# A change to a kernel

A Trainium2 kernel in raw Bass. Each change is traced through the code before it is run; then its result is given, and at the end why.

## The inputs

From the reference program:

~~~python
D_MODEL = 1024
BATCH = 1
SEQ = 256
DEPTH = 2
MOBA_HEADS = 8
HEAD_DIM = D_MODEL // MOBA_HEADS
ROT_DIM = HEAD_DIM // 4
ROPE_THETA = 500000.0
MOBA_BLOCK = 256
MOBA_TOPK = 3
MOBA_Q_CHUNK = 32
DSA_HEADS = 8
DSA_KV_HEADS = 2
DSA_TOPK_MAX = 256
DSA_Q_CHUNK = 128
IDX_HEADS = 8
IDX_DIM = 64
IDX_ROT_DIM = IDX_DIM // 4
D_FF = -(-8 * D_MODEL // (3 * 256)) * 256
MOBA_W = MOBA_HEADS * HEAD_DIM
DSA_QW = DSA_HEADS * HEAD_DIM
DSA_KVW = DSA_KV_HEADS * HEAD_DIM
IDX_QW = IDX_HEADS * IDX_DIM
IN_SIZES = (MOBA_W, MOBA_W, MOBA_W, DSA_QW, DSA_KVW, DSA_KVW, IDX_QW, IDX_DIM, IDX_HEADS, D_MODEL, D_MODEL)
N_IN = 3 * MOBA_W + DSA_QW + 2 * DSA_KVW + IDX_QW + IDX_DIM + IDX_HEADS + 2 * D_MODEL
N_MOD = 6
NORM_EPS = 1e-6
NEG_INF = -1e30
kernel_name = "hybrid_moba_dsa_gated_block"
_drawn_inputs = setup_inputs
def setup_inputs(seed: int = 0) -> dict:
    key = jax.random.key(seed)
    ks = jax.random.split(key, 16)
    f32 = jnp.float32
    x = jax.random.normal(ks[0], (BATCH, SEQ, D_MODEL), f32)
    c = jax.random.normal(ks[1], (BATCH, D_MODEL), f32)
    offset = jax.random.randint(ks[2], (BATCH, 1), 0, 4096, dtype=jnp.int32)
    positions = (offset + jnp.arange(SEQ, dtype=jnp.int32)[None, :]).astype(jnp.int32)
    def nrm(k, shape, fan_in):
        return jax.random.normal(k, shape, f32) * (fan_in ** -0.5)
    def gain(k):
        return 1.0 + 0.05 * jax.random.normal(k, (DEPTH, D_MODEL), f32)
    return {
        "x": x,
        "c": c,
        "positions": positions,
        "w_ada": nrm(ks[3], (DEPTH, D_MODEL, N_MOD * D_MODEL), D_MODEL),
        "b_ada": 0.01 * jax.random.normal(ks[4], (DEPTH, N_MOD * D_MODEL), f32),
        "g_pre_mix": gain(ks[5]),
        "g_post_mix": gain(ks[6]),
        "w_in": nrm(ks[7], (DEPTH, D_MODEL, N_IN), D_MODEL),
        "w_out": nrm(ks[8], (DEPTH, D_MODEL, D_MODEL), D_MODEL),
        "g_pre_ffn": gain(ks[9]),
        "g_post_ffn": gain(ks[10]),
        "w_gate": nrm(ks[11], (DEPTH, D_MODEL, D_FF), D_MODEL),
        "w_up": nrm(ks[12], (DEPTH, D_MODEL, D_FF), D_MODEL),
        "w_down": nrm(ks[13], (DEPTH, D_FF, D_MODEL), D_FF),
    }
def setup_inputs(seed=0):
    import zlib
    import numpy as np
    out = dict(_drawn_inputs(seed))
    spreads = {}
    factors = {}
    for name, (base, spread) in spreads.items():
        noise = np.random.default_rng([zlib.crc32(name.encode()), seed]).standard_normal(out[name].shape)
        drawn = base * np.exp(spread * noise) if base else spread * noise
        out[name] = __import__('jax').numpy.asarray(drawn.astype(out[name].dtype))
    for name, factor in factors.items():
        out[name] = (out[name] * factor).astype(out[name].dtype)
    return out
~~~

## The kernel

This version passes the check below. Parts that the changes do not touch are left out, as marked.

~~~python
from contextlib import ExitStack
import numpy as np
import concourse.bass as bass
from concourse import mybir
P = 128
D = 1024
SEQ = 256
DEPTH = 2
TT = SEQ // P
KT = D // P
DH = 128
HALF = DH // 4 // 2
# ... lines 13 to 15 left out
N_TOP = SEQ // 4
# ... lines 17 to 32 left out
FFN_UNIT = OUT_UNIT + KT // 2
UNITS = FFN_UNIT + 3 * N_FF
RAW, RING = 3, 5
# ... lines 36 to 44 stand in the diff
I32 = mybir.dt.int32
ALU = mybir.AluOpType
ACT = mybir.ActivationFunctionType
SH1, SC1, GT1, SH2, SC2, GT2 = range(6)
# ... lines 49 to 58 left out
def two_pi_parts():
    rest, parts = 2 * np.pi, []
    for low in (9, 21, 33, 45):
        part = np.floor(rest * 2.0 ** low) / 2.0 ** low
        parts.append(float(part))
        rest -= part
# ... lines 65 to 70 left out
SPLITS = {2: [u + RING for u in (0, 1, 2)], 3: [u + RING for u in (3, 4)]} \
    | {s: [u + RING for u in chunk_units(0, s - 1)] for s in range(4, N_CHUNK + 1)} \
    | {N_CHUNK + 1: [OUT_UNIT + RING], N_CHUNK + 2: [OUT_UNIT + 1 + RING]}
MADE = [p for l in range(DEPTH) for p in (
    (l, GT1), (l, SC2), (l, SH2), (l, GT2), (l + 1, SC1), (l + 1, SH1))][:PARTS * DEPTH - 2]
# ... lines 76 to 83 left out
    if l + 1 < DEPTH:
        return (0, 2, 3, 3, 3, 3, 3, 3, 2, 2, 0), (4, 8)
    return (1, 1, 1, 1, 1, 1, 1, 1, 0, 0, 0), (9,)
# ... lines 87 to 94 stand in the diff
def squares(n, half=1):
    return n + 1 if n < TT else TT + 2 * (n - TT) + half + 1
def last_norm(n):
# ... lines 98 to 104 stand in the diff
        def sem(name):
            return ctx.enter_context(nc.semaphore(name))
        ps = ctx.enter_context(nc.psum_tensor("ps", [P, 8, 512], F32))
        QKT, SCO, PTB, OUT = 4, 5, 6, 7
# ... lines 109 to 111 left out
        w_hi = sb("w_hi", [P, RING, UNIT], F32R)
        w_lo = sb("w_lo", [P, RING, UNIT], F32R)
        ada = sb("ada", [P, ADA_RING, PIECE])
        x = sb("x", [P, TT, D])
        t_hi = sb("t_hi", [P, KT, SEQ], F32R)
        t_lo = sb("t_lo", [P, KT, SEQ], F32R)
        m_hi = sb("m_hi", [P, 2, 2, SEQ], F32R)
        m_lo = sb("m_lo", [P, 2, 2, SEQ], F32R)
        mixed = sb("mixed", [P, TT, D])
        wide_t = sb("wide_t", [P, 4, D])
        scale_t, shift_t, gate_t, acc = (wide_t[:, i, :] for i in range(4))
        tables = (gate_t, scale_t, shift_t)
        pj = sb("pj", [P, 3, TT, 512])
        hbuf = pj[:, :, :, :].rearrange("p b t n -> p b (t n)")
        junk = hbuf[:, 2, :]
# ... lines 127 to 130 left out
        c_rows = region[:, :]
# ... lines 132 to 134 left out
        qkT = sb("qkT", [P, 512])
# ... lines 136 to 140 left out
        score = sb("score", [P, 3 * P])
        keep = sb("keep", [P, 3 * P])
        ffn_m = sb("ffn_m", [P, TT, 256])
        rope_a, rope_b = ffn_m[:, 0, :], ffn_m[:, 1, :]
        const = sb("const", [P, N_CONST])
        ident = const[:, 0:P]
        causal = const[:, P:4 * P]
        inv_freq = const[:, 4 * P:4 * P + HALF]
        ones = sb("ones", [P, P])
        pos = sb("pos", [P, TT], I32)
        cT = sb("cT", [P, KT])
        cs = sb("cs", [P, KT])
        cols = sb("cols", [P, 3, KT])
# ... lines 154 to 156 left out
        ang = sb("ang", [P, 7, TT, HALF])
# ... lines 158 to 164 left out
        ssq = sb("ssq", [P, TT, 2])
        rstd = sb("rstd", [P, TT])
        rms = sb("rms", [P, TT, 2])
# ... lines 168 to 173 stand in the diff
        s_c = sem("c_landed")
        s_const = sem("const_landed")
        s_x = sem("x_landed")
        s_raw = [sem(f"raw_landed{i}") for i in range(RAW)]
# ... lines 178 to 184 stand in the diff
        s_shift = sem("shift_table")
        s_reduced = sem("modulation_reduced")
        s_ang = sem("angles")
# ... lines 188 to 195 left out
        s_cs = sem("silu_c")
        s_sin = sem("sines")
# ... lines 198 to 229 left out
        s_turn = sem("act_turned")
        s_y = sem("sublayer_out")
        s_up = sem("up_projected")
# ... lines 233 to 239 stand in the diff
        s_first_h = sem("first_h_made")
# ... lines 241 to 248 stand in the diff
            return 2 * t + c + 1 if c < 2 else 2 * c + t + 1
        def turn_no(kind, i):
            return {"h1": -4, "mix": 0, "h2": 4, "m": 8}[kind] + i + 1
# ... lines 252 to 255 left out
        def vhead(c, b=0):
            dsa, h = HEAD_CHUNKS[c - FIRST_HEAD]
            return ATTENDED.index((dsa, h + b))
# ... lines 259 to 270 left out
        def wait_multiplied(eng, U):
            l, u = U // UNITS, U % UNITS
            if u in used_units[l]:
                eng.wait_ge(s_used, l * N_USED + used_units[l].index(u) + 1)
# ... lines 275 to 281 left out
            else:
                j = [up_unit(j) + 1 for j in range(N_FF)].index(u)
                eng.wait_ge(s_up, 2 * (l * N_FF + j) + 2)
        block = ctx.enter_context(nc.Block())
        @block.sync
        def _(sp):
            pieces = [0]
            def load_unit(l, u):
# ... lines 290 to 292 left out
                if U >= RAW:
                    sp.wait_ge(s_lo, U - RAW + 1)
                n = unit_cols(U // UNITS, U % UNITS)
                sp.dma_start(raw[:, U % RAW, 0:n], w_stream[U // UNITS, U % UNITS, :, 0:n]).then_inc(s_raw[U % RAW], 16)
            def load_pieces(count):
                for _ in range(count):
                    n = pieces[0]
                    l, part = MADE[n // KT]
                    dst, landed, _ = piece_at(n)
                    if n >= ADA_RING:
                        sp.wait_ge(s_adause, n - ADA_RING + 1)
# ... lines 304 to 323 stand in the diff
                        load_unit(l, u)
                    load_pieces(sum(mix_pieces(l, 1)))
                for s in range(2, N_CHUNK + 3):
# ... lines 327 to 340 left out
            for t in range(TT):
                for i in range(2):
                    sp.wait_ge(s_final, 2 * t + i + 1)
                    sp.dma_start(out[t, :, 512 * i:512 * i + 512],
                                 x[:, t, 512 * i:512 * i + 512]).then_inc(s_out, 16)
            sp.wait_ge(s_out, 2 * 16 * TT)
        @block.gpsimd
        def _(pool):
            links = [0]
            def link(ins):
                ins.then_inc(s_pool, 1)
                links[0] += 1
                pool.wait_ge(s_pool, links[0])
            zeroed = [0]
            def seed(buf, l, part, landed):
# ... lines 356 to 358 left out
                pool.dma_start(buf[0:1, :], b_ada[l:l + 1, part * D:(part + 1) * D]).then_inc(landed, 16)
            def reduce(n, i):
                pool.wait_ge(s_adause, KT * (n + 1))
                nc.gpsimd.partition_all_reduce(acc[:, :], tables[i][:, :], P, bass.bass_isa.ReduceOp.add).then_inc(s_reduced, 1)
                pool.wait_ge(s_reduced, n + 1)
            def finish(n, i, l, which):
                reduce(n, i)
                pool.dma_start(tables[i][:, :], gains[which, l:l + 1, :].broadcast_to([P, D])).then_inc(s_gain, 16)
# ... lines 367 to 370 left out
            pool.wait_ge(s_const, 32)
            link(nc.gpsimd.tensor_copy(posf[:, :], pos[:, :]))
            th, turns, r, quarter, high, low, part = (ang[:, i] for i in range(7))
            for t in range(TT):
                ins = nc.gpsimd.tensor_scalar(th[:, t, :], inv_freq, posf[:, t:t + 1], None, ALU.mult)
            link(ins)
            link(nc.gpsimd.tensor_scalar(turns, th, 1.0 / (2 * np.pi), ROUND, ALU.mult, ALU.add))
            link(nc.gpsimd.tensor_scalar(turns, turns, -ROUND, None, ALU.add))
            link(nc.gpsimd.tensor_scalar(high, turns, ROUND * 2.0 ** 11, None, ALU.add))
            link(nc.gpsimd.tensor_scalar(high, high, -ROUND * 2.0 ** 11, None, ALU.add))
            link(nc.gpsimd.tensor_tensor(low, turns, high, ALU.subtract))
            parts = two_pi_parts()
            for which, i in ((high, 0), (low, 0), (high, 1), (low, 1), (high, 2), (low, 2), (high, 3)):
                link(nc.gpsimd.tensor_scalar(part, which, parts[i], None, ALU.mult))
                link(nc.gpsimd.tensor_tensor(r, th if which is high and i == 0 else r, part, ALU.subtract))
            link(nc.gpsimd.tensor_scalar(r, r, PI_IN, -PI_IN, ALU.min, ALU.max))
            link(nc.gpsimd.tensor_scalar(quarter, r, np.pi / 2, None, ALU.add))
            link(nc.gpsimd.tensor_scalar(turns, quarter, np.pi, -2 * np.pi, ALU.is_gt, ALU.mult))
            link(nc.gpsimd.tensor_tensor(quarter, quarter, turns, ALU.add))
            nc.gpsimd.tensor_scalar(quarter, quarter, PI_IN, -PI_IN, ALU.min, ALU.max).then_inc(s_ang, 1)
            pool.wait_ge(s_sin, 1)
            sine, cosine = ang[:, 4], ang[:, 5]
            for w, c_t, s_t, step in ((HALF, cos_t, sin_t, 1), (IHALF, icos_t, isin_t, HALF // IHALF)):
                for i in range(2):
                    nc.gpsimd.tensor_copy(c_t[:, :, i * w:(i + 1) * w], cosine[:, :, ::step])
# ... lines 396 to 402 stand in the diff
                if l:
                    pool.wait_ge(s_xup, xup_no(l - 1, False, 1))
# ... lines 405 to 417 left out
                if more:
                    pool.wait_ge(s_h, 8 * l + 4)
                    seed(scale_t, l + 1, SC1, s_bias[1])
                    seed(shift_t, l + 1, SH1, s_bias[2])
# ... lines 422 to 428 left out
        def _(act):
            def split_hi(l, u):
                U = l * UNITS + u
                if U >= DEPTH * UNITS:
                    return
                n = unit_cols(U // UNITS, U % UNITS)
                act.wait_ge(s_raw[U % RAW], 16 * (U // RAW + 1))
                if U >= RING:
                    wait_multiplied(act, U - RING)
                nc.scalar.activation(w_hi[:, U % RING, 0:n], raw[:, U % RAW, 0:n], ACT.Copy).then_inc(s_hi, 1)
            def copy_chunk(l, c, t):
# ... lines 440 to 443 left out
                if c == 0:
                    nc.scalar.activation(kiw[:, t, :], src[:, 0:SMALL], ACT.Copy)
                    nc.scalar.activation(pj[:, 1, t, 0:HALF_QI], src[:, SMALL:FIRST_COLS[0]], ACT.Copy).then_inc(s_pj, 1)
                    return
                dst = pj[:, c % 3, t, :]
                if c == 1:
                    nc.scalar.activation(dst[:, HALF_QI:2 * HALF_QI], src[:, 0:HALF_QI], ACT.Copy).then_inc(s_pj, 1)
# ... lines 451 to 457 left out
                if c == 2:
                    nc.scalar.activation(dst[:, 0:256], src[:, 0:256], ACT.Copy)
                    nc.scalar.activation(vb[:, t, :], src[:, 256:512], ACT.Copy).then_inc(s_pj, 1)
                elif not is_pair(c):
                    nc.scalar.activation(dst[:, 0:384], src[:, 0:384], ACT.Copy)
                    nc.scalar.activation(dst[:, 384:512], src[:, 384:512], ACT.Tanh, scale=0.5).then_inc(s_pj, 1)
                else:
# ... lines 465 to 467 left out
                    nc.scalar.activation(d[:, :, 1, :], q[:, :, 1, :], ACT.Tanh, scale=0.5).then_inc(s_pj, 1)
# ... lines 469 to 479 left out
            def copy_probT(l, v):
# ... lines 481 to 485 left out
                nc.scalar.activation(probT, ps[:, PTB, 0:3 * P], ACT.Copy).then_inc(s_pT, 1)
            def copy_qkT(l, c):
                act.wait_ge(s_qT, l * N_QT + c - 1)
                if c == 2:
                    nc.scalar.activation(kbT[:, :], ps[:, QKT, :], ACT.Copy).then_inc(s_qkT, 1)
# ... lines 491 to 493 left out
                nc.scalar.activation(qkT[:, :], ps[:, QKT, :], ACT.Copy).then_inc(s_qkT, 1)
            def copy_index(l):
                act.wait_ge(s_iT, l * 3 + 1)
                nc.scalar.activation(kiT[:, :], ps[:, OUT, 0:SEQ], ACT.Copy).then_inc(s_iqk, 1)
                for i, bank in enumerate((QKT, PTB)):
                    act.wait_ge(s_iT, l * 3 + 2 + i)
                    nc.scalar.activation(region[:, 512 * i:512 * i + 512], ps[:, bank, :], ACT.Copy).then_inc(s_iqk, 1)
# ... lines 501 to 507 left out
            def act_hi(l, kind, i, dst, src):
                act.wait_ge(s_turn, l * N_TURN + turn_no(kind, i))
                nc.scalar.activation(dst, src, ACT.Copy).then_inc(s_act_hi, 1)
# ... lines 511 to 514 left out
            def h_rest(l, kind):
                for i in range(2):
                    act.wait_ge(s_taken, 4 * l + (2 if kind == "h2" else 0) + i - 1)
                    nc.scalar.activation(t_lo[:, 4 * i:4 * i + 4, 0:P], ps[:, PTB + i, :].rearrange("p (k n) -> p k n", k=4),
                                         ACT.Copy).then_inc(s_act_lo, 1)
# ... lines 520 to 526 left out
            def sum_squares(n):
# ... lines 528 to 534 left out
                if l < 0:
                    nc.scalar.activation(ps[:, 0:2, :].rearrange("p b n -> p (b n)"), x[:, t, :], ACT.Square,
                                         scale=(2.0 * D) ** -0.5, accum_out=ssq[:, t, 0:1]).then_inc(s_sq, 1)
                    return
                for half in range(2):
# ... lines 540 to 544 left out
                    nc.scalar.activation(junk[:, cols], ps[:, 2 * t + half, :] if of == "y" else x[:, t, cols], ACT.Square,
                                         scale=float(D) ** -0.5, accum_out=ssq[:, t, half:half + 1]).then_inc(s_sq, 1)
# ... lines 547 to 549 left out
            def call_root(count):
# ... lines 551 to 554 left out
                nc.scalar.activation(called[:, :], ones[:, 0:1], ACT.Sqrt).then_inc(s_called, 1)
            def border(l, mid):
                to, kind = (l, "h2") if mid else (l + 1, "h1")
                own = [n for n, norm in enumerate(NORMS) if norm[:2] == (l, mid)]
                for n in own:
                    if l >= 0 and NORMS[n][2:] == ("x", 1):
                        h_hi(to, kind, 0)
                        h_rest(to, kind)
                    sum_squares(n)
# ... lines 564 to 569 stand in the diff
                nc.scalar.activation(ffn_m[:, k % 2, :], ps[:, QKT + k % 4, 0:SEQ], ACT.Identity,
# ... lines 571 to 591 stand in the diff
                copy_chunk(l, 0, 0)
                if l:
                    for u in range(RAW, RING):
                        split_hi(l, u)
                copy_chunk(l, 1, 0)
                for s in range(2, N_CHUNK + 3):
# ... lines 598 to 603 left out
                    for u in SPLITS[s][:-1]:
                        split_hi(l, u)
                    if is_head(s - 2):
                        softmax_exp(l, vhead(s - 2))
                    if s == N_CHUNK + 1:
                        split_hi(l, SPLITS[s][-1])
# ... lines 610 to 632 left out
                for j in range(N_FF):
# ... lines 634 to 638 left out
                    for t in range(TT):
# ... lines 640 to 646 left out
                        nc.scalar.activation(ffn_s[:, t, :], ps[:, QKT + t, 0:256], ACT.Silu).then_inc(s_silu, 1)
# ... lines 648 to 658 left out
        def _(dve):
            links = [0]
            def link(ins):
                ins.then_inc(s_dve, 1)
                links[0] += 1
                dve.wait_ge(s_dve, links[0])
            def split_lo(l, u):
                U = l * UNITS + u
                if U >= DEPTH * UNITS:
                    return
                n = unit_cols(U // UNITS, U % UNITS)
                dve.wait_ge(s_hi, U + 1)
                nc.vector.tensor_tensor(w_lo[:, U % RING, 0:n], raw[:, U % RAW, 0:n],
                                        w_hi[:, U % RING, 0:n].bitcast(F32), ALU.subtract).then_inc(s_lo, 1)
            pieces = [0]
            def add_pieces(many):
                for _ in range(many):
                    m = pieces[0]
                    k, part = m % KT, m // KT
                    buf = tables[part % 3]
                    if k == 0:
                        dve.wait_ge(s_bias[part % 3], 16 * (part // 3 + 1))
# ... lines 681 to 684 left out
                    nc.vector.scalar_tensor_tensor(out=buf[:, :], in0=src, scalar=cs[:, k:k + 1],
                                                   in1=buf[:, :], op0=ALU.mult, op1=ALU.add).then_inc(s_adause, 1)
                    pieces[0] += 1
            def first_rms():
# ... lines 689 to 694 left out
                for t, (u, y, e, sq) in enumerate(tiles):
                    linked(t, nc.vector.tensor_scalar(u, sq, EPS / 2, None, ALU.add))
                for t, (u, y, e, sq) in enumerate(tiles):
                    dve.wait_ge(s_dve, done[t])
                    linked(t, nc.vector.tensor_scalar(y.bitcast(I32), u.bitcast(I32), -0.5, RSQRT_BITS, ALU.mult, ALU.add))
                for step in range(NEWTON):
                    for t, (u, y, e, sq) in enumerate(tiles):
                        dve.wait_ge(s_dve, done[t])
                        linked(t, nc.vector.scalar_tensor_tensor(out=e, in0=y, scalar=u, in1=y, op0=ALU.mult, op1=ALU.mult))
                    for t, (u, y, e, sq) in enumerate(tiles):
                        dve.wait_ge(s_dve, done[t])
                        ins = nc.vector.scalar_tensor_tensor(out=y, in0=e, scalar=1.5, in1=y, op0=ALU.subtract, op1=ALU.mult)
                        if step < NEWTON - 1:
                            linked(t, ins)
# ... lines 709 to 719 stand in the diff
                nc.vector.tensor_scalar(first_scale[:, k:k + 1], ps[:, QKT + k % 4, SEQ:SEQ + 1], cols[:, 1, k:k + 1],
                                        cols[:, 0, k:k + 1], ALU.add, ALU.mult)
                dve.wait_ge(s_first_sh, k + 1)
                nc.vector.tensor_tensor(first_shift[:, 1, k:k + 1], first_shift[:, 0, k:k + 1], cols[:, 2, k:k + 1],
                                        ALU.add).then_inc(s_first_cols, 1)
            def first_lo(k):
                dve.wait_ge(s_first_hi, k + 1)
                nc.vector.tensor_tensor(t_lo[:, k, :], ffn_m[:, k % 2, :], t_hi[:, k, :].bitcast(F32),
                                        ALU.subtract).then_inc(s_first_lo, 1)
            def make_table(n):
                table, extra = ((gate_t, 0.0), (scale_t, 1.0))[(n - 1) % 2]
                dve.wait_ge(s_gain, 16 * n)
                nc.vector.scalar_tensor_tensor(out=table[:, :], in0=acc[:, :], scalar=extra, in1=table[:, :],
                                               op0=ALU.add, op1=ALU.mult).then_inc(s_table, 1)
            def rotate(src, dst, heads, width, cos, sin, done):
# ... lines 735 to 737 left out
                for t in range(TT):
                    cb = cos[:, t:t + 1, :].broadcast_to([P, heads, width])
                    sn = sin[:, t:t + 1, :].broadcast_to([P, heads, width])
                    nc.vector.tensor_tensor(a[:, t], src[:, t], cb, ALU.mult)
                    ins = nc.vector.tensor_tensor(b[:, t], src[:, t], sn, ALU.mult)
                link(ins)
                for t in range(TT):
# ... lines 745 to 749 left out
                    ins = nc.vector.tensor_tensor(x2, a1[:, :, half:], b1[:, :, 0:half], ALU.add)
# ... lines 751 to 786 left out
            def gate_head(l, c, b):
# ... lines 788 to 796 left out
                for t in range(TT):
                    dst = gtmp[:, t, :] if merge else mixed[:, t, cols]
                    ins = nc.vector.scalar_tensor_tensor(out=dst, in0=ps[:, OUT, t * P:(t + 1) * P],
                                                         scalar=rinv[:, t:t + 1], in1=gates[:, t, :],
                                                         op0=ALU.mult, op1=ALU.mult)
                if merge:
                    link(ins)
                    ins = nc.vector.tensor_tensor(mixed[:, :, cols], mixed[:, :, cols], gtmp, ALU.add)
                ins.then_inc(s_gated, 1)
                dve.wait_ge(s_gated, l * HEADS + v + 1)
            def add_index(l, i):
                dve.wait_ge(s_relu, 4 * l + i + 1)
                for b in range(2):
                    for t, cols in enumerate((slice(0, P), slice(P, 3 * P))):
                        first = i == 0 and b == 0
                        ins = nc.vector.scalar_tensor_tensor(
# ... lines 813 to 828 left out
            def act_lo(l, kind, i, dst, src, hi):
                dve.wait_ge(s_act_hi, l * N_SPLIT + turn_no(kind, i))
# ... lines 831 to 842 left out
            def scaled(l, mid, t):
                dve.wait_ge(s_xup, xup_no(l, mid, t))
                for half in range(2):
                    cols = slice(512 * half, 512 * half + 512)
                    nc.vector.tensor_tensor(hbuf[:, t, cols], x[:, t, cols], scale_t[:, cols], ALU.mult).then_inc(s_dve, 1)
# ... lines 848 to 851 left out
            def normed(l, mid, t):
                inverse_root(NORMS.index((l, mid, "x", t)))
                wait_rstd(dve, NORMS.index((l, mid, "x", t)))
                dve.wait_ge(s_dve, made[t])
                for i in range(2):
                    cols = slice(512 * i, 512 * i + 512)
                    shift = shift_t[:, cols]
                    nc.vector.scalar_tensor_tensor(out=hbuf[:, t, cols], in0=hbuf[:, t, cols],
                                                   scalar=rstd[:, t:t + 1], in1=shift,
                                                   op0=ALU.mult, op1=ALU.add).then_inc(s_h, 1)
                    if i == 0 and t == 0:
                        first_half(NORMS.index((l, mid, "y", 1)))
            def first_half(n):
                t = NORMS[n][3]
                dve.wait_ge(s_sq, squares(n, 0))
                nc.vector.tensor_scalar(base[:, t:t + 1], ssq[:, t, 0:1], EPS, None, ALU.add).then_inc(s_base, 1)
            def negated_squares(n):
# ... lines 869 to 871 left out
                nc.vector.tensor_scalar(rms[:, t, 0:1], ssq[:, t, 1:2], base[:, t:t + 1], -ROOT_K, ALU.add,
                                        ALU.mult).then_inc(s_dve, 1)
# ... lines 874 to 882 left out
            def corrected(t):
# ... lines 884 to 886 left out
                nc.vector.scalar_tensor_tensor(out=y, in0=e, scalar=1.875, in1=y, op0=ALU.add, op1=ALU.mult).then_inc(s_rstd, 1)
            def gated(l, mid, t):
# ... lines 889 to 896 left out
                for half in range(2):
                    cols = slice(512 * half, 512 * half + 512)
                    dve.wait_ge(s_sq, squares(n, half))
                    nc.vector.tensor_tensor(hbuf[:, t, cols], ps[:, 2 * t + half, :], gate_t[:, cols],
                                            ALU.mult).then_inc(s_dve, 1)
# ... lines 902 to 919 left out
            def added(l, mid, t):
                wait_rstd(dve, NORMS.index((l, mid, "y", t)))
                dve.wait_ge(s_dve, made[t])
                if not mid and l + 1 == DEPTH:
                    for i in range(2):
                        cols = slice(512 * i, 512 * i + 512)
                        nc.vector.scalar_tensor_tensor(out=x[:, t, cols], in0=hbuf[:, t, cols], scalar=rstd[:, t:t + 1],
                                                       in1=x[:, t, cols], op0=ALU.mult, op1=ALU.add).then_inc(s_final, 1)
                    return
                for i in range(2):
                    cols = slice(512 * i, 512 * i + 512)
                    nc.vector.scalar_tensor_tensor(out=x[:, t, cols], in0=hbuf[:, t, cols], scalar=rstd[:, t:t + 1],
                                                   in1=x[:, t, cols], op0=ALU.mult, op1=ALU.add).then_inc(s_xup, 1)
            made = [0, 0]
            def border(l, mid):
                to, kind = (l, "h2") if mid else (l + 1, "h1")
# ... lines 936 to 945 left out
                if more:
                    scaled(l, mid, 1)
# ... lines 948 to 953 stand in the diff
                                           ssq[:, 1, 0:1]).then_inc(s_sq, 1)
            dve.wait_ge(s_sq, TT)
            first_rms()
            wait_rstd(dve, 1)
            nc.vector.tensor_scalar(hbuf[:, 1, :], x[:, 1, :], rstd[:, 1:2], None, ALU.mult).then_inc(s_xn, 1)
# ... lines 959 to 974 stand in the diff
                        split_lo(l, u)
                    add_pieces(sum(mix_pieces(l, 1)))
                for s in range(2, N_CHUNK + 1):
# ... lines 978 to 987 left out
                    for u in SPLITS[s][:-1]:
                        split_lo(l, u)
# ... lines 990 to 1018 left out
                for j in range(N_FF):
# ... lines 1020 to 1026 left out
                    for t in range(TT):
# ... lines 1028 to 1033 left out
                        nc.vector.tensor_tensor(ffn_m[:, t, :], ffn_s[:, t, :], ps[:, QKT + t, 256:512],
                                                ALU.mult).then_inc(s_m, 1)
# ... lines 1036 to 1049 left out
        def _(pe):
# ... lines 1051 to 1054 left out
            def hi_then_lo(l, kind, t, dst, cols, unit):
                for part in ("hi", "lo"):
                    for k in range(KT):
                        U, a = l * UNITS + unit(k), (k % 4) * cols
                        if k % 4 == 0:
                            if part == "hi":
                                pe.wait_ge(s_act_hi, l * N_SPLIT + turn_no(kind, 2 * t + k // 4))
                                if t == 0:
                                    pe.wait_ge(s_lo, U + 1)
                            else:
                                pe.wait_ge(s_act_lo, l * N_SPLIT + turn_no(kind, 2 * t + k // 4))
# ... lines 1066 to 1078 left out
            def project(l, c, t, between=None):
                units = chunk_units(l, c)
                cols = FIRST_COLS[c] if c < 2 else 512
                bank = (c % 2) + 2 * t
# ... lines 1083 to 1088 left out
                if c == 0:
                    hi_then_lo(l, "h1", t, ps[:, bank, 0:cols], cols, lambda k: units[k // 4]).then_inc(s_mm, 1)
# ... lines 1091 to 1119 left out
            def turn(dst, blocks, signal):
                for i, blk in enumerate(blocks):
                    ins = nc.tensor.transpose(dst[:, i * P:(i + 1) * P], blk, ident)
                ins.then_inc(signal, 1)
            def turn_h(l, kind, t):
                for i in range(2):
                    pe.wait_ge(s_h, 8 * l - (4 if kind == "h1" else 0) + 2 * t + i + 1)
                    if t:
                        pe.wait_ge(s_act_lo, l * N_SPLIT + turn_no(kind, i))
# ... lines 1129 to 1158 left out
            def scores(l, c, b):
# ... lines 1160 to 1171 left out
                nc.tensor.matmul(ps[:, SCO, P:3 * P], q[:, P:SEQ], k, start=True, stop=True).then_inc(s_sco, 1)
            def turn_prob(l, v):
# ... lines 1174 to 1179 left out
                turn(ps[:, PTB, :], [prob[:, i * P:(i + 1) * P] for i in range(3)], s_prT)
# ... lines 1181 to 1190 left out
                nc.tensor.matmul(ps[:, OUT, P:2 * P], probT[:, P:2 * P], val[:, 0, :], start=True, stop=False)
                nc.tensor.matmul(ps[:, OUT, P:2 * P], probT[:, 2 * P:3 * P], val[:, 1, :],
                                 start=False, stop=True).then_inc(s_av, 1)
# ... lines 1194 to 1210 stand in the diff
                per = KT // len(units)
                u = units[k // per]
                pe.wait_ge(s_lo, u + 1)
                pe.wait_ge(s_first_lo, k + 1)
                a = (k % per) * cols
                ins = product(ps[:, c + 2 * t, 0:cols], t_hi[:, k, t * P:(t + 1) * P], t_lo[:, k, t * P:(t + 1) * P],
                              w_hi[:, u % RING, a:a + cols], w_lo[:, u % RING, a:a + cols], k == 0, k == KT - 1)
                if k == KT - 1:
                    ins.then_inc(s_mm, 1)
                elif t == 1 and k == per - 1:
                    ins.then_inc(s_used, 1)
            def first_products(k, chunks):
                for t in range(TT):
                    for c in chunks:
                        first_product(c, t, k)
            def first_phase():
                pe.wait_ge(s_ones, 1)
                fill(2, ones[:, :], ones[:, :], P, FIRST_FILL[0])
                pe.wait_ge(s_c_row, 16)
                for half in range(2):
                    ins = nc.tensor.matmul(ps[:, PTB + half, :], ones[0:1, :], c_rows[0:1, 512 * half:512 * half + 512],
# ... lines 1232 to 1259 stand in the diff
                    pe.wait_ge(s_qkT, l * N_QT + N_QT - 1 + i)
                if i:
                    pe.wait_ge(s_act_lo, l * N_SPLIT + turn_no("mix", i - 1))
                turn(ps[:, QKT, :],
                     [mixed[:, t, (2 * i + k) * P:(2 * i + k + 1) * P] for k in range(2) for t in range(TT)], s_turn)
# ... lines 1265 to 1269 left out
            def up(l, j, t, between=None):
                if j == 0:
                    ins = hi_then_lo(l, "h2", t, ps[:, QKT + t, :], 512, lambda k: up_unit(0) + k // 4)
# ... lines 1273 to 1297 left out
            for l in range(DEPTH):
# ... lines 1299 to 1344 left out
                fill(SCO, t_hi[:, 0, 0:P], t_hi[:, 0:2, :], 2 * SEQ, MIXER_FILL)
                turn_h(l, "h2", 0)
                fill(SCO, m_hi[:, 0, 0, 0:P], m_hi[:, 0, :, :], 2 * SEQ, TURN_FILL)
# ... lines 1348 to 1358 left out
                    if j < N_FF - 1:
                        down_chunk(l, j - 1, 1)
# ... lines 1361 to 1367 stand in the diff
    w_in, w_out, w_gate, w_up, w_down = map(f, (w_in, w_out, w_gate, w_up, w_down))
    sizes = (D, D, D, D, KV_HEADS * DH, KV_HEADS * DH, IH * IDH, IDH, IH, D, D)
    qa, ka, va, qb, kb, vb, qi, ki, wi, ga, gb, end = np.concatenate([[0], np.cumsum(sizes)])
# ... lines 1371 to 1375 left out
    stream = np.zeros((DEPTH, UNITS, P, UNIT), np.float32)
    for l in range(DEPTH):
        def put(u, rows):
            k = rows.shape[0] // P
            flat = rows.reshape(k, P, -1).transpose(1, 0, 2).reshape(P, -1)
            stream[l, u, :, :flat.shape[1]] = flat
        for n in range(N_CHUNK):
            units = chunk_units(l, n)
            rows = D // len(units)
# ... lines 1385 to 1388 left out
        for j in range(N_FF):
            both = np.concatenate([w_gate[l][:, 256 * j:256 * j + 256], w_up[l][:, 256 * j:256 * j + 256]], axis=1)
            for i in range(2):
                put(up_unit(j) + i, both[i * 512:(i + 1) * 512])
# ... lines 1393 to 1401 stand in the diff
    const[:, P:2 * P] = np.where(past, 0.0, NEG)
    const[:, 3 * P:4 * P] = np.where(past, 0.0, NEG)
    const[:, 4 * P:] = (THETA ** (-np.arange(HALF) / HALF)).astype(np.float32)
    return {
        "x_in": f(x).reshape(TT, P, D).transpose(1, 0, 2),
        "c_in": f(c).reshape(KT, P).T,
        "pos_in": f(positions).reshape(TT, P).T,
# ... lines 1409 to 1415 stand in the diff
        "w_stream": stream,
    }
def kernel(**inputs):
# ... lines 1419 to 1421 left out
    arrays = {k: np.ascontiguousarray(v) for k, v in laid_out(**inputs).items()}
    args = [nc.dram_tensor(n, arrays[n].shape, mybir.dt.from_np(arrays[n].dtype), kind="ExternalInput").ap() for n in _INS]
    out = nc.dram_tensor("out", (TT, P, D), F32, kind="ExternalOutput").ap()
    hybrid_decoder_trunk(nc, *args, out)
    r = run_bass_kernel_spmd(nc, [arrays], core_ids=[0])
    return r.results[0]["out"].reshape(1, SEQ, D)
~~~

## The check

Each version is built for the chip and then run in the instruction-level simulator with its race detector on. The run must end, and the outputs must be finite and agree with the reference within bounds. A version can fail by a data race, a semaphore race, a deadlock, NaN or inf, wrong values, a read of memory that it has not written, or a refusal by the build. The simulator fills memory that was never written with NaN and refuses most reads of bytes that still belong to an earlier tile.

## Change 1, to the kernel above

~~~diff
--- before.py
+++ after.py
@@ -36,9 +36,11 @@
 PIECE = 1024
 PARTS = 6
 ADA_RING = 2
-FIRST_RING = 3
-FIRST_ORDER = ((0, False), (0, True), (1, False), (2, False), (1, True), (3, False), (2, True), (4, False),
-               (5, False), (6, False), (3, True), (7, False), (4, True))
+PAIRS = KT // 2
+FIRST_ORDER = (("scale", 0), ("unit", 0), ("shift", 0), ("shift", 1), ("unit", 1),
+               ("scale", 1), ("shift", 2), ("shift", 3), ("unit", 2),
+               ("scale", 2), ("shift", 4), ("shift", 5), ("scale", 3), ("shift", 6), ("shift", 7),
+               ("unit", 3), ("unit", 4))
 N_CONST = P + 3 * P + HALF
 F32 = mybir.dt.float32
 F32R = mybir.dt.float32r
@@ -87,8 +89,7 @@
 def up_splits(j):
     ahead = [OUT_UNIT + 2 + RING, OUT_UNIT + 3 + RING] if j == 0 else [down_unit(j - 2) + RING] if j > 1 else []
     return ahead, [up_unit(j) + RING, up_unit(j) + 1 + RING]
-FIRST_SPLIT = (0, 2, 3, 6)
-FIRST_FILL = (4, 14, 2, 4, 4)
+FIRST_FILL = (4, 4, 24)
 MIXER_FILL, FFN_FILL, TURN_FILL = 8, 9, 1
 NORMS = [(-1, False, "x", t) for t in range(TT)] + [n for l in range(DEPTH) for n in (
     (l, mid, of, t) for mid in (True, False) for t in range(TT) for of in ("yx" if mid or l + 1 < DEPTH else "y"))]
@@ -98,7 +99,7 @@
     return max((m for m in range(n) if NORMS[m][3] == NORMS[n][3]), default=None)
 ATTENDED = [(dsa, h + b) for dsa, h in HEAD_CHUNKS for b in range(1 + dsa)]
 HEADS = len(ATTENDED)
-def hybrid_decoder_trunk(nc, x_in, c_in, pos_in, const_in, c_row, cols_in, ada_first, w_ada, b_ada, gains, w_stream, out):
+def hybrid_decoder_trunk(nc, x_in, c_in, pos_in, const_in, c_row, cols_in, scale_first, shift_first, w_ada, b_ada, gains, w_stream, out):
     with ExitStack() as ctx:
         def sb(name, shape, dt=F32):
             return ctx.enter_context(nc.sbuf_tensor(name, shape, dt))
@@ -168,6 +169,7 @@
         base = sb("base", [P, TT])
         root = sb("root", [P, TT])
         called = sb("called", [P, 1])
+        pick = sb("pick", [P, 1])
         nmax = sb("nmax", [P, 2, TT])
         rsum = sb("rsum", [P, 2, TT])
         rinv = sb("rinv", [P, TT])
@@ -178,7 +180,8 @@
         s_ada = [sem(f"ada_landed{i}") for i in range(ADA_RING)]
         s_bias = [sem(f"bias_landed{i}") for i in range(3)]
         s_cols = sem("columns_landed")
-        s_first = [sem(f"first_block_landed{i}") for i in range(FIRST_RING)]
+        s_scale_in = [sem(f"first_scale_block_landed{i}") for i in range(2)]
+        s_shift_in = [sem(f"first_shift_block_landed{i}") for i in range(4)]
         s_gain = sem("gain_landed")
         s_out = sem("out_stored")
         s_zero = sem("sum_zeroed")
@@ -233,7 +236,12 @@
         s_c_row = sem("c_row_landed")
         s_c_wide = sem("c_row_spread")
         s_c_rows = sem("silu_c_rows")
-        s_mod = sem("first_scale_summed_and_x_turned")
+        s_pick = sem("pick_column_made")
+        s_cs_wide = sem("silu_c_repeated")
+        s_rows = sem("first_scale_partial_rows")
+        s_rows_sb = sem("first_scale_rows_copied")
+        s_mod = sem("first_scale_column_summed")
+        s_first_t = sem("x_turned")
         s_xn = sem("x_normed")
         s_first_sh = sem("first_shift_summed")
         s_first_cols = sem("first_scale_and_shift_ready")
@@ -241,8 +249,10 @@
         s_first_hi = sem("first_hi_split")
         s_first_lo = sem("first_lo_split")
         N_MM, N_ROPE, N_QT, N_TURN, N_SPLIT = 2 * N_CHUNK, N_CHUNK, N_CHUNK - 2, 12 + 2 * N_FF, 12 + 2 * N_FF
-        first_at = (mixed[:, :, :].rearrange("p t n -> p (t n)"),
-                    wide_t[:, 0:2, :].rearrange("p t n -> p (t n)"), wide_t[:, 2:4, :].rearrange("p t n -> p (t n)"))
+        scale_at = (mixed[:, :, :].rearrange("p t n -> p (t n)"), wide_t[:, 2:4, :].rearrange("p t n -> p (t n)"))
+        shift_at = (wide_t[:, 0, :], wide_t[:, 1, :], ada[:, 0, :], ada[:, 1, :])
+        cs_wide = qkT[:, 0:KT * 32].rearrange("p (k n) -> p k n", k=KT)
+        scale_rows = (score[:, 0:2 * P], keep[:, 0:2 * P])
         def piece_at(n):
             return ada[:, n % ADA_RING, :], s_ada[n % ADA_RING], 16 * (n // ADA_RING + 1)
         def mm_no(c, t):
@@ -304,20 +314,19 @@
                     k = n % KT
                     sp.dma_start(dst, w_ada[l, k * P:(k + 1) * P, part * D:(part + 1) * D]).then_inc(landed, 16)
                     pieces[0] += 1
-            sp.dma_start(cT[:], c_in).then_inc(s_c, 16)
-            sp.dma_start(c_rows[0:1, :], c_row).then_inc(s_c_row, 16)
             sp.dma_start(x[:, :, :], x_in).then_inc(s_x, 16)
-            sp.dma_start(const[:], const_in).then_inc(s_const, 16)
-            sp.dma_start(pos[:], pos_in).then_inc(s_const, 16)
-            sp.dma_start(cols[:, :, :], cols_in).then_inc(s_cols, 16)
-            for i, is_unit in FIRST_ORDER:
-                if is_unit:
+            for kind, i in FIRST_ORDER:
+                if kind == "unit":
                     load_unit(0, i)
-                    continue
-                if i >= FIRST_RING:
-                    sp.wait_ge(s_mod, i - FIRST_RING + 1)
-                    sp.wait_ge(s_first_sh, i - FIRST_RING + 1)
-                sp.dma_start(first_at[i % FIRST_RING], ada_first[i, :, :]).then_inc(s_first[i % FIRST_RING], 16)
+                elif kind == "scale":
+                    if i >= 2:
+                        sp.wait_ge(s_rows, i - 1)
+                    sp.dma_start(scale_at[i % 2], scale_first[i, :, :]).then_inc(s_scale_in[i % 2], 16)
+                else:
+                    if i >= 4:
+                        sp.wait_ge(s_first_sh, i - 3)
+                    sp.dma_start(shift_at[i % 4], shift_first[i, :, :]).then_inc(s_shift_in[i % 4], 16)
+            sp.wait_ge(s_first_sh, KT)
             for l in range(DEPTH):
                 if l:
                     for u in range(RAW, RING):
@@ -396,7 +405,7 @@
                 nc.gpsimd.tensor_copy(s_t[:, :, 0:w], sine[:, :, ::step])
                 ins = nc.gpsimd.tensor_scalar(s_t[:, :, w:], sine[:, :, ::step], -1.0, None, ALU.mult)
             ins.then_inc(s_rope_t, 1)
-            pool.wait_ge(s_mod, KT)
+            pool.wait_ge(s_rows, PAIRS)
             pool.wait_ge(s_first_sh, KT)
             for l in range(DEPTH):
                 n = l * PARTS
@@ -564,6 +573,7 @@
                 if l >= 0 and to < DEPTH:
                     h_hi(to, kind, 1)
             def first_hi(k):
+                act.wait_ge(s_first_t, k + 1)
                 act.wait_ge(s_first_cols, k + 1)
                 if k > 1:
                     act.wait_ge(s_first_lo, k - 1)
@@ -571,21 +581,36 @@
                                      bias=first_shift[:, 1, k:k + 1], scale=first_scale[:, k:k + 1]).then_inc(s_first_h, 1)
                 act.wait_ge(s_first_h, k + 1)
                 nc.scalar.activation(t_hi[:, k, :], ffn_m[:, k % 2, :], ACT.Copy).then_inc(s_first_hi, 1)
+            def copy_rows(p):
+                act.wait_ge(s_rows, p + 1)
+                nc.scalar.activation(scale_rows[p % 2], ps[:, QKT + 2 * p % 4, 2 * P:4 * P], ACT.Copy).then_inc(s_rows_sb, 1)
+            act.dma_start(c_rows[0:1, :], c_row).then_inc(s_c_row, 16)
+            act.dma_start(cT[:], c_in).then_inc(s_c, 16)
+            act.dma_start(const[:], const_in).then_inc(s_const, 16)
+            act.dma_start(pos[:], pos_in).then_inc(s_const, 16)
+            act.dma_start(cols[:, :, :], cols_in).then_inc(s_cols, 16)
             act.wait_ge(s_c, 16)
             nc.scalar.activation(cs[:, :], cT[:, :], ACT.Silu).then_inc(s_cs, 1)
+            act.wait_ge(s_cs, 1)
+            nc.scalar.activation(cs_wide, cs[:, :].rearrange("p (k o) -> p k o", o=1).broadcast_to([P, KT, 32]),
+                                 ACT.Copy).then_inc(s_cs_wide, 1)
             sum_squares(0)
             act.wait_ge(s_c_wide, 1)
             nc.scalar.activation(c_rows, ps[:, PTB:PTB + 2, :].rearrange("p b n -> p (b n)"), ACT.Silu).then_inc(s_c_rows, 1)
             wait_rstd(act, 0)
             nc.scalar.activation(hbuf[:, 0, :], x[:, 0, :], ACT.Copy, scale=rstd[:, 0:1]).then_inc(s_xn, 1)
-            for k in range(KT):
-                if k in FIRST_SPLIT:
-                    split_hi(0, FIRST_SPLIT.index(k))
-                if k == KT - 2:
-                    act.wait_ge(s_ang, 1)
-                    nc.scalar.activation(ang[:, 4:6], ang[:, 2:4], ACT.Sin).then_inc(s_sin, 1)
-                first_hi(k)
-            split_hi(0, RING - 1)
+            for p in range(PAIRS):
+                copy_rows(p)
+                if p == 0:
+                    split_hi(0, 0)
+                first_hi(2 * p)
+                first_hi(2 * p + 1)
+                if p < 2:
+                    split_hi(0, p + 1)
+            split_hi(0, 3)
+            act.wait_ge(s_ang, 1)
+            nc.scalar.activation(ang[:, 4:6], ang[:, 2:4], ACT.Sin).then_inc(s_sin, 1)
+            split_hi(0, 4)
             act.wait_ge(s_const, 32)
             nc.scalar.activation(minus[:, :], ident, ACT.Copy, scale=-1.0).then_inc(s_minus, 1)
             for l in range(DEPTH):
@@ -709,11 +734,10 @@
                         else:
                             ins.then_inc(s_rstd, 1)
             def first_sums(k):
-                block = first_at[k % FIRST_RING]
-                dve.wait_ge(s_first[k % FIRST_RING], 16 * (k // FIRST_RING + 1))
+                dve.wait_ge(s_shift_in[k % 4], 16 * (k // 4 + 1))
                 if k:
                     dve.wait_ge(s_first_sh, k)
-                nc.vector.tensor_tensor_reduce(junk, block[:, D:], c_rows, 1.0, 0.0, ALU.mult, ALU.add,
+                nc.vector.tensor_tensor_reduce(junk, shift_at[k % 4], c_rows, 1.0, 0.0, ALU.mult, ALU.add,
                                                first_shift[:, 0, k:k + 1]).then_inc(s_first_sh, 1)
             def first_columns(k):
                 dve.wait_ge(s_mod, k + 1)
@@ -948,6 +972,10 @@
                     normed(l, mid, 1)
                     h_lo(to, kind)
             nc.vector.memset(ones[:, :], 1.0).then_inc(s_ones, 1)
+            link(nc.vector.memset(pick[:, :], 0.0))
+            for j in range(4):
+                ins = nc.vector.memset(pick[32 * j:32 * j + 1, :], 1.0)
+            ins.then_inc(s_pick, 1)
             dve.wait_ge(s_ones, 1)
             dve.wait_ge(s_x, 16)
             nc.vector.tensor_tensor_reduce(junk, x[:, 1, :], x[:, 1, :], 0.5 / D, 0.0, ALU.mult, ALU.add,
@@ -959,16 +987,18 @@
             dve.wait_ge(s_cols, 16)
             link(nc.vector.tensor_scalar(cols[:, 1, :], cols[:, 1, :], 1.0, None, ALU.add))
             dve.wait_ge(s_c_rows, 1)
-            for k in range(KT):
-                first_sums(k)
-                if k:
-                    first_lo(k - 1)
-                first_columns(k)
-                if k in FIRST_SPLIT[:-1]:
-                    split_lo(0, FIRST_SPLIT.index(k))
-            split_lo(0, RING - 2)
-            first_lo(KT - 1)
-            split_lo(0, RING - 1)
+            split_lo(0, 0)
+            for p in range(PAIRS):
+                first_sums(2 * p)
+                first_columns(2 * p)
+                first_sums(2 * p + 1)
+                first_lo(2 * p)
+                first_columns(2 * p + 1)
+                first_lo(2 * p + 1)
+                if p < 2:
+                    split_lo(0, p + 1)
+            split_lo(0, 3)
+            split_lo(0, 4)
             for l in range(DEPTH):
                 if l:
                     for u in range(RAW, RING):
@@ -1194,17 +1224,27 @@
             def fill(bank, stationary, moving, cols, count):
                 for _ in range(count):
                     nc.tensor.matmul(ps[:, bank, 0:cols], stationary, moving, start=True, stop=True)
-            def first_block(k):
-                block, bank = first_at[k % FIRST_RING], QKT + k % 4
-                pe.wait_ge(s_first[k % FIRST_RING], 16 * (k // FIRST_RING + 1))
+            def partial_rows(p):
+                bank = QKT + 2 * p % 4
+                pe.wait_ge(s_scale_in[p % 2], 16 * (p // 2 + 1))
+                if p > 1:
+                    pe.wait_ge(s_first_h, 2 * p - 3)
+                for k in range(KT):
+                    j = 32 * (k % 4)
+                    ins = nc.tensor.matmul(ps[j:j + 32, bank, 2 * P:4 * P], cs_wide[:, k, :],
+                                           scale_at[p % 2][:, k * 2 * P:(k + 1) * 2 * P], start=k < 4, stop=k > 3)
+                ins.then_inc(s_rows, 1)
+            def scale_columns(p):
+                pe.wait_ge(s_rows_sb, p + 1)
+                for i in range(2):
+                    if p > 1:
+                        pe.wait_ge(s_first_h, 2 * p + i - 3)
+                    nc.tensor.matmul(ps[:, QKT + (2 * p + i) % 4, 2 * P:3 * P], scale_rows[p % 2][:, i * P:(i + 1) * P],
+                                     pick[:, :].broadcast_to([P, P]), start=True, stop=True).then_inc(s_mod, 1)
+            def turn_first(k):
                 if k > 3:
                     pe.wait_ge(s_first_h, k - 3)
-                for i in range(KT):
-                    nc.tensor.matmul(ps[:, bank, SEQ:SEQ + P], block[:, i * P:(i + 1) * P],
-                                     cs[:, i:i + 1].broadcast_to([P, P]), start=i == 0, stop=i == KT - 1)
-                if k == 0:
-                    pe.wait_ge(s_xn, TT)
-                turn(ps[:, bank, :], [hbuf[:, t, k * P:(k + 1) * P] for t in range(TT)], s_mod)
+                turn(ps[:, QKT + k % 4, :], [hbuf[:, t, k * P:(k + 1) * P] for t in range(TT)], s_first_t)
             def first_product(c, t, k):
                 units = chunk_units(0, c)
                 cols = FIRST_COLS[c]
@@ -1232,28 +1272,32 @@
                                            start=True, stop=True)
                 ins.then_inc(s_c_wide, 1)
                 fill(2, ones[:, :], ones[:, :], P, FIRST_FILL[1])
-                pe.wait_ge(s_cs, 1)
+                pe.wait_ge(s_cs_wide, 1)
+                pe.wait_ge(s_c_rows, 1)
+                partial_rows(0)
                 pe.wait_ge(s_const, 32)
-                first_block(0)
-                fill(3, ones[:, :], ones[:, :], P, FIRST_FILL[2])
-                first_block(1)
-                fill(3, ones[:, :], ones[:, :], P, FIRST_FILL[3])
-                first_products(0, (0,))
-                fill(3, ones[:, :], ones[:, :], P, FIRST_FILL[4])
-                pe.wait_ge(s_c_rows, 1)
-                first_block(2)
-                first_products(1, (0,))
-                first_block(3)
+                pe.wait_ge(s_xn, TT)
+                for k in range(4):
+                    turn_first(k)
+                pe.wait_ge(s_pick, 1)
+                scale_columns(0)
+                fill(2, ones[:, :], ones[:, :], P, FIRST_FILL[2])
+                for k in range(2):
+                    first_products(k, (0,))
+                partial_rows(1)
                 for k in range(2):
                     first_products(k, (1,))
+                scale_columns(1)
                 first_products(2, (0, 1))
-                for k in range(4, KT - 1):
-                    first_block(k)
-                    if k == KT - 2:
-                        first_block(KT - 1)
-                    first_products(k - 1, (0, 1))
-                for k in (KT - 2, KT - 1):
-                    first_products(k, (0, 1))
+                first_products(3, (0, 1))
+                for p in range(2, PAIRS):
+                    partial_rows(p)
+                    if p == 2:
+                        for k in range(4, KT):
+                            turn_first(k)
+                    scale_columns(p)
+                    first_products(2 * p, (0, 1))
+                    first_products(2 * p + 1, (0, 1))
             def turn_mixed(l, i):
                 pe.wait_ge(s_gated, l * HEADS + 1 + max(v for v, (_, h) in enumerate(ATTENDED) if h // 2 == i))
                 if i < 2:
@@ -1361,7 +1405,7 @@
                 down_chunk(l, N_FF - 1, 0)
                 for j in (N_FF - 2, N_FF - 1):
                     down_chunk(l, j, 1)
-_INS = ("x_in", "c_in", "pos_in", "const_in", "c_row", "cols_in", "ada_first", "w_ada", "b_ada", "gains", "w_stream")
+_INS = ("x_in", "c_in", "pos_in", "const_in", "c_row", "cols_in", "scale_first", "shift_first", "w_ada", "b_ada", "gains", "w_stream")
 def laid_out(x, c, positions, w_ada, b_ada, g_pre_mix, g_post_mix, w_in, w_out, g_pre_ffn, g_post_ffn,
              w_gate, w_up, w_down):
     f = lambda a: np.asarray(a)
@@ -1393,9 +1437,8 @@
             put(down_unit(j), w_down[l][256 * j:256 * j + 256])
     part = lambda a, i: f(a)[0][..., i * D:(i + 1) * D]
     column = lambda a: a.reshape(KT, P).T
-    ada_first = np.concatenate([
-        part(w_ada, SC1).reshape(KT, P, KT, P).transpose(2, 1, 0, 3).reshape(KT, P, D),
-        part(w_ada, SH1).reshape(D, KT, P).transpose(1, 2, 0)], axis=2)
+    scale_first = part(w_ada, SC1).reshape(KT, P, PAIRS, 2 * P).transpose(2, 1, 0, 3).reshape(PAIRS, P, 2 * D)
+    shift_first = part(w_ada, SH1).reshape(D, KT, P).transpose(1, 2, 0)
     const = np.zeros((P, N_CONST), np.float32)
     const[:, 0:P] = np.eye(P)
     past = np.arange(P)[None, :] <= np.arange(P)[:, None]
@@ -1409,7 +1452,8 @@
         "const_in": const,
         "c_row": np.ascontiguousarray(f(c)).reshape(1, D),
         "cols_in": np.stack([column(f(g_pre_mix)[0]), column(part(b_ada, SC1)), column(part(b_ada, SH1))], axis=1),
-        "ada_first": ada_first,
+        "scale_first": scale_first,
+        "shift_first": shift_first,
         "w_ada": f(w_ada),
         "b_ada": f(b_ada),
         "gains": np.stack([f(g_pre_mix), f(g_post_mix), f(g_pre_ffn), f(g_post_ffn)]),
~~~

### Trace

1. Hunks in order.
- Constants: `PAIRS = 4`, new `FIRST_ORDER` with scale, shift and unit loads; `FIRST_FILL` shortened.
- Signature and `_INS`: `scale_first`, `shift_first` replace `ada_first`.
- New `pick` [P,1]; semaphores `s_scale_in[2]`, `s_shift_in[4]`, `s_pick`, `s_cs_wide`, `s_rows`, `s_rows_sb`, `s_first_t`; `s_mod` redefined.
- Aliases: `scale_at` = mixed, wide_t[2:4]; `shift_at` = wide_t[0], wide_t[1], ada[0], ada[1]; `cs_wide` in qkT; `scale_rows` in score, keep.
- SP: small loads removed, ring loads, final `s_first_sh >= KT`.
- Pool: waits `s_rows >= PAIRS`.
- ACT: `s_first_t` wait, `copy_rows`, small DMAs, `cs_wide`, loop by pairs, Sin moved.
- DVE: `first_sums` on `shift_at`, `pick` memsets, loop by pairs.
- PE: `partial_rows`, `scale_columns`, `turn_first`, new `first_phase` order. Banks 4 to 7.
- Host layouts.

2. Values. `QKT + 2 * p % 4` is 4 + ((2p) % 4): banks 4, 6, 4, 6. `scale_first[p][part, k*256+n]` is W[k*128+part, p*256+n]. `partial_rows` writes quadrant k % 4, columns 256:512, with start for k < 4 and accumulation for k = 4..7. The Trainium skill, PSUM — Partial Sum Buffer, states that a start clears written-bits only in the quadrants written, so the four groups are independent. `scale_columns` contracts over partitions against `pick`, which is 1 at 0, 32, 64, 96, so it sums the four partial rows into column 256 of bank 4 + k % 4, the column `first_columns` reads as `SEQ:SEQ + 1`. The arithmetic agrees.

3. Legality. The outputs start at partitions 0, 32, 64, 96 with 32 stationary columns. The memsets start at quadrant boundaries. ACT can issue DMAs. `pick` holds 4 bytes a partition in SBUF. `pick` is zeroed under `link` before the ones; `cs_wide` is written after `act.wait_ge(s_cs, 1)` and read after `pe.wait_ge(s_cs_wide, 1)`.

4. Semaphore counts. `s_scale_in[0]` gets scale 0 and scale 2; scale 2 is issued after `s_rows >= 1`, which follows PE's wait for 16. Scale 3 waits `s_rows >= 2` in the same way. Shift i ≥ 4 waits `s_first_sh >= i - 3`: shift 4 needs 1, shift 7 needs 4, each the read of that slot. `s_const` is waited at 32 only. No wait value can be met by two different transfers.

5. Is there a cycle on SP? Units 3 and 4 come last and need `s_lo` 1 and 2; unit 2 precedes scale 2. DVE `split_lo(0, 1)` after pair 0 needs ACT `split_hi(0, 1)` and unit 1, loaded without a wait. Shift 6 needs `first_sums(2)`, which follows `split_lo(0, 1)` only. PE `first_products(k, (1,))` before `scale_columns(1)` needs the chunk-1 unit. `chunk_units` is left out. If that unit were 2 for k = 0, 1, then `split_lo(0, 2)` would follow `first_lo(3)`, needing `scale_columns(1)`, a cycle. The old order ran `first_products(k, (1,))` for k = 0, 1 after `first_block(3)`, with unit 1 split at k = 2 and unit 2 at k = 3, and `first_products(2, (0, 1))` next; this does not settle it, and no finding rests on it.

6. Pair 0, bank 4. PE order: `partial_rows(0)` increments `s_rows` to 1; then waits for `s_const` and `s_xn`; then `turn_first(0)` transposes into `ps[:, 4, 0:256]`. ACT's `copy_rows(0)` waits only `s_rows >= 1` and reads `ps[:, 4, 256:512]`. Does anything order the transposes after that read? `turn_first` waits `s_first_h` only `if k > 3`. `s_xn >= 2` needs ACT's `hbuf[:, 0, :]` copy, which precedes `copy_rows(0)` on ACT, so both PE and ACT are released at about the same moment. The wait `s_rows_sb >= 1` comes later, inside `scale_columns(0)`. A TensorE write and a ScalarE read of bank 4, all four quadrants, are unordered. The Trainium skill, PSUM — Partial Sum Buffer, states that two engines on one bank × quadrant collide even on disjoint columns. This is a PSUM bank conflict, with no ordering on any schedule.

7. Pair 0 onward, other readers. `first_columns(0)` reads bank 4 column 256 after `s_mod >= 1`; the transposes precede that matmul on PE, and matmuls complete in order. `first_hi(0)` follows `s_first_cols`. The increment sits on the second DVE instruction, as before the change. Bank 5 is read after `s_mod >= 2`, its last PE write until `turn_first(5)`.

8. Pair 1, bank 6. `turn_first(2)` precedes `partial_rows(1)` on PE; the start clears bits, not data, so columns 0:256 survive. `copy_rows(1)` reads bank 6 while PE runs `first_products` into banks c + 2t = 1, 3. `scale_columns(1)` waits `s_rows_sb >= 2`. Banks 6 and 7 are PTB; their earlier ACT read is closed by `pe.wait_ge(s_c_rows, 1)`. This pair is clean.

9. Pair 2, bank 4 again. `partial_rows(2)` waits `s_first_h >= 1`, the ACT read of bank 4 by `first_hi(0)`. Then `turn_first(4)` waits `s_first_h >= 1`, already met, and writes `ps[:, 4, 0:256]` directly after `s_rows` reaches 3, while `copy_rows(2)` reads `ps[:, 4, 256:512]`. The conflict of step 6 recurs. `turn_first(5..7)` wait 2, 3, 4, covering `first_hi(1..3)`.

10. Pair 3, bank 6. `partial_rows(3)` waits `s_first_h >= 3`; `turn_first(6)` is earlier on PE; `scale_columns(3)` waits `s_rows_sb >= 4`. `scale_rows[1]` is rewritten after `s_rows >= 4`, which follows `scale_columns(1)` on PE. Ordered.

11. Aliased SBUF. `ada` is reloaded by `load_pieces` after `sp.wait_ge(s_first_sh, KT)`. Pool reuses wide_t after `s_rows >= 4` and `s_first_sh >= 8`. `junk` is `hbuf[:, 2]`, apart from the transposed rows 0 and 1. The later writers of qkT, score, keep and mixed are partly left out; those printed depend on later PE work. The moved Sin waits `s_ang`, and Pool's wait on `s_sin` depends on nothing after it.

12. Weighing. Values, semaphores and SBUF reuse close on printed lines; the deadlock question of step 5 hangs on an unseen function and would arise later than pair 0's conflict. The unordered PE transpose and ACT copy on bank 4 in step 6 is met first and lacks ordering on every schedule, repeated in step 9. The forecast is a data race reported as a PSUM bank conflict.

Verdict before the run: it fails with a data race (chance of passing: 17 in 100).

### Result

The version failed with a data race.

~~~text
PsumBankConflict: PSUM bank conflict (core 0): Activation READ(ps) and the earlier PE WRITE(ps) both use PSUM bank 4, partitions 0-31, and nothing orders them: the earlier instruction is PE instruction #20 and engine Activation is only synchronized with PE instructions through #18.
Prior Instruction I-4276 :  PE Matmult out=[dt.float32@ps_set+2176:[[4096, 128], [1, 128]]] in=[dt.float32@const_set:[[528, 128], [1, 128]], dt.float32@pj_set+1024:[[3072, 128], [1, 128]]] start_tensor_calc=True stop_tensor_calc=True is_transpose=True tile_size=(128, 128) tile_position=(0, 0)  update:S[x_turned]++1
Current Instruction I-668 : ACT Activation wait:S[first_scale_partial_rows]>=1 out=[dt.float32@score_set:[[384, 128], [1, 256]]] in=[dt.float32@ps_set+2304:[[4096, 128], [1, 256]], 0, 1, 0] func=ActivationFunctionType.Copy  update:S[first_scale_rows_copied]++1
~~~

## Trying a fix

Steps 6 and 9 found this fault. PE #20, the transpose signalling `x_turned`, writes bank 4, while `copy_rows(0)` reads it after `first_scale_partial_rows` >= 1, ordered through PE #18 only. `turn_first(0)` needs `s_rows_sb` 1 and `turn_first(4)` needs 3; the bank 6 turns need nothing new.

~~~diff
--- before.py
+++ after.py
@@ -1243,4 +1243,6 @@
                                      pick[:, :].broadcast_to([P, P]), start=True, stop=True).then_inc(s_mod, 1)
             def turn_first(k):
+                if k % 4 == 0:
+                    pe.wait_ge(s_rows_sb, k // 2 + 1)
                 if k > 3:
                     pe.wait_ge(s_first_h, k - 3)
~~~

Both turns into bank 4 now follow the copy of the partial rows, and the other turns precede the next partial rows in their bank or follow `s_first_h`. The copies `copy_rows(0)` and `copy_rows(2)` need no later transpose, and `scale_columns` already waits for the same counts, so no cycle is added. The remaining risk is the left-out `chunk_units`: chunk 1 likely uses unit 1 in layer 0, but unit 2 would deadlock before `scale_columns(1)`. A pass is more likely. Chance of passing: 77 in 100.

The patched version passed the check.

The patched version passed, which bears out the missing order on bank 4; it was not run on a chip. The patch cures the fault. It gives up the overlap of `turn_first(0)` and `turn_first(4)` with the copies, and the turns queued behind them on PE wait too. The run did not test the wait for 3 apart from the wait for 1. No further place to mend shows. The forecast's unit for chunk 1 was a guess at left-out lines. Its sentence about the other turns does not fit `turn_first(1)` and `turn_first(3)`: they write banks 5 and 7, which never hold partial rows, and they wait for no `s_first_h`. They need nothing new all the same.

## Why change 1 failed

The deciding rule is in the Trainium skill, PSUM — Partial Sum Buffer: two engines must be ordered per bank × quadrant, not per address, so disjoint columns do not help.

Before the change, ScalarE first read bank 4 in `first_hi`, behind `s_first_cols` and so behind `s_mod`, which the last transpose raised.

A chip would be harmed whenever the two accesses overlap in time: that page reports status 1004 and mostly wrong data for the colliding reader.

The trace in hindsight. Step 6 decided it, naming the reported pair, bank and missing wait.

Two steps hold false words, neither affecting the outcome. Step 5, "follows `split_lo(0, 1)` only": `first_sums(2)` also follows all of pair 0 on DVE, including `first_columns(0)`, which waits `s_mod >= 1` from PE. Step 8, "Banks 6 and 7 are PTB": `PTB` is 6 and bank 7 is `OUT`.

Step 5's cycle rested on the left-out `chunk_units`. The patched version keeps that order and ends in the simulator, so the cycle does not arise there. Step 11 rested partly on left-out writers. Step 9's second conflict was not reported, since the failing run did not get that far; the patched version orders that pair as well.

To carry over. When a change adds a ScalarE or VectorE read of one part of a PSUM bank, check every TensorE write issued to the same bank and quadrants after the semaphore increment the read waits on, disjoint columns included. Each such write must be ordered after the read's completion, by a wait of its own or by one that already stands before it on TensorE, unless another wait of the reader orders the write before the read.
